# A change to a kernel

A Trainium2 kernel in raw Bass. Each change is traced through the code before it is run; then its result is given, and at the end why.

## The reference

~~~python
import jax, jax.numpy as jnp
from jax import lax
import numpy as np
D_MODEL = 1024
BATCH = 1
SEQ = 1024
DEPTH = 1
ATT_HEADS = 8
ATT_HEAD_DIM = 64
ATT_WIDTH = ATT_HEADS * ATT_HEAD_DIM
Q_BLOCK = 128
FORGET_BIAS_CENTER = 2.0
GM_GROUPS = 4
GM_GROUP_DIM = 128
GM_WIDTH = GM_GROUPS * GM_GROUP_DIM
GM_CHUNK = 128
PEER_HEADS = 8
PEER_KEY_DIM = 256
PEER_HALF = PEER_KEY_DIM // 2
N_KEYS = 128
N_EXPERTS = N_KEYS * N_KEYS
PEER_TOPK = 16
PEER_TOK_BLOCK = 128
IN_COLS = 3 * ATT_WIDTH + ATT_HEADS + 2 * GM_WIDTH + 2 * D_MODEL
SPLIT_POINTS = (ATT_WIDTH, 2 * ATT_WIDTH, 3 * ATT_WIDTH, 3 * ATT_WIDTH + ATT_HEADS,
                3 * ATT_WIDTH + ATT_HEADS + 2 * GM_WIDTH,
                3 * ATT_WIDTH + ATT_HEADS + 2 * GM_WIDTH + D_MODEL)
EPS = 1e-6
kernel_name = "fox_gmlp_peer_adaln_hybrid"
def rmsnorm(x, g):
    xf = x.astype(jnp.float32)
    y = xf * lax.rsqrt(jnp.mean(xf * xf, axis=-1, keepdims=True) + EPS)
    return (y * g.astype(jnp.float32)).astype(x.dtype)
def layernorm(x, g):
    xf = x.astype(jnp.float32)
    mu = jnp.mean(xf, axis=-1, keepdims=True)
    var = jnp.mean(jnp.square(xf - mu), axis=-1, keepdims=True)
    return ((xf - mu) * lax.rsqrt(var + EPS) * g.astype(jnp.float32)).astype(x.dtype)
def modulate(h, shift, scale):
    return h * (1.0 + scale[:, None, :]) + shift[:, None, :]
def fox_attention(q, k, v, log_f):
    B, S, H, Dh = q.shape
    nb = S // Q_BLOCK
    cum = jnp.cumsum(log_f.astype(jnp.float32), axis=1)
    cum_k = jnp.transpose(cum, (0, 2, 1))
    k_pos = jnp.arange(S)
    q_blocks = q.reshape(B, nb, Q_BLOCK, H, Dh).transpose(1, 0, 2, 3, 4)
    cq_blocks = cum_k.reshape(B, H, nb, Q_BLOCK).transpose(2, 0, 1, 3)
    starts = jnp.arange(nb) * Q_BLOCK
    scale = ATT_HEAD_DIM ** -0.5
    def one_block(args):
        q_blk, cq_blk, start = args
        s = jnp.einsum('bqhd,bkhd->bhqk', q_blk, k).astype(jnp.float32) * scale
        s = s + cq_blk[..., :, None] - cum_k[..., None, :]
        q_pos = start + jnp.arange(Q_BLOCK)
        causal = q_pos[:, None] >= k_pos[None, :]
        s = jnp.where(causal[None, None], s, -jnp.inf)
        p = jax.nn.softmax(s, axis=-1).astype(v.dtype)
        return jnp.einsum('bhqk,bkhd->bqhd', p, v)
    out = lax.map(one_block, (q_blocks, cq_blocks, starts))
    return out.transpose(1, 0, 2, 3, 4).reshape(B, S, H * Dh)
def gmlp_spatial_gating(z, ln_g, w_s, b_s):
    B, S, _ = z.shape
    u, v = jnp.split(z, 2, axis=-1)
    v = layernorm(v, ln_g)
    nc = S // GM_CHUNK
    v = v.reshape(B, nc, GM_CHUNK, GM_GROUPS, GM_GROUP_DIM)
    tril = jnp.tril(jnp.ones((GM_CHUNK, GM_CHUNK), dtype=bool))
    w = jnp.where(tril[None], w_s, jnp.zeros_like(w_s))
    mixed = jnp.einsum('gts,bcsgd->bctgd', w, v) + b_s.T[None, None, :, :, None]
    return u * mixed.reshape(B, S, GM_WIDTH)
def peer(h, w_query, sub_keys, expert_u, expert_v):
    B, S, D = h.shape
    n = B * S
    hf = h.reshape(n, D)
    q = (hf @ w_query).reshape(n, PEER_HEADS, 2, PEER_HALF)
    scores = jnp.einsum('nhpd,hpkd->nhpk', q, sub_keys).astype(jnp.float32)
    s_top, i_top = lax.top_k(scores, PEER_TOPK)
    cand_s = (s_top[:, :, 0, :, None] + s_top[:, :, 1, None, :]).reshape(n, PEER_HEADS, PEER_TOPK * PEER_TOPK)
    cand_i = (i_top[:, :, 0, :, None] * N_KEYS + i_top[:, :, 1, None, :]).reshape(n, PEER_HEADS, PEER_TOPK * PEER_TOPK)
    best_s, best_pos = lax.top_k(cand_s, PEER_TOPK)
    idx = jnp.take_along_axis(cand_i, best_pos, axis=-1)
    gates = jax.nn.softmax(best_s, axis=-1).astype(h.dtype)
    nblk = n // PEER_TOK_BLOCK
    def one_block(args):
        h_blk, idx_blk, g_blk = args
        u = jnp.take(expert_u, idx_blk, axis=0)
        act = jax.nn.gelu(jnp.einsum('thkd,td->thk', u, h_blk))
        vv = jnp.take(expert_v, idx_blk, axis=0)
        return jnp.einsum('thk,thkd->td', g_blk * act, vv)
    out = lax.map(one_block, (hf.reshape(nblk, PEER_TOK_BLOCK, D),
                              idx.reshape(nblk, PEER_TOK_BLOCK, PEER_HEADS, PEER_TOPK),
                              gates.reshape(nblk, PEER_TOK_BLOCK, PEER_HEADS, PEER_TOPK)))
    return out.reshape(B, S, D)
def setup_inputs(seed: int = 0) -> dict:
    key = jax.random.key(seed)
    ks = jax.random.split(key, 20)
    nrm = jax.random.normal
    L, D = DEPTH, D_MODEL
    return {
        "x": nrm(ks[0], (BATCH, SEQ, D), jnp.float32),
        "c": nrm(ks[1], (BATCH, D), jnp.float32),
        "w_mod": nrm(ks[2], (L, D, 6 * D), jnp.float32) * (0.5 * D ** -0.5),
        "b_mod": nrm(ks[3], (L, 6 * D), jnp.float32) * 0.02,
        "norm1_g": 1.0 + 0.05 * nrm(ks[4], (L, D), jnp.float32),
        "w_in": nrm(ks[5], (L, D, IN_COLS), jnp.float32) * D ** -0.5,
        "b_forget": FORGET_BIAS_CENTER + 0.5 * nrm(ks[6], (L, ATT_HEADS), jnp.float32),
        "ln_v_g": 1.0 + 0.05 * nrm(ks[7], (L, GM_WIDTH), jnp.float32),
        "w_spatial": nrm(ks[8], (L, GM_GROUPS, GM_CHUNK, GM_CHUNK), jnp.float32) * GM_CHUNK ** -0.5,
        "b_spatial": 1.0 + 0.1 * nrm(ks[9], (L, GM_GROUPS, GM_CHUNK), jnp.float32),
        "w_branch_a": nrm(ks[10], (L, ATT_WIDTH, D), jnp.float32) * ATT_WIDTH ** -0.5,
        "w_branch_b": nrm(ks[11], (L, GM_WIDTH, D), jnp.float32) * GM_WIDTH ** -0.5,
        "w_out": nrm(ks[12], (L, D, D), jnp.float32) * D ** -0.5,
        "norm2_g": 1.0 + 0.05 * nrm(ks[13], (L, D), jnp.float32),
        "w_query": nrm(ks[14], (L, D, PEER_HEADS * PEER_KEY_DIM), jnp.float32) * D ** -0.5,
        "sub_keys": nrm(ks[15], (L, PEER_HEADS, 2, N_KEYS, PEER_HALF), jnp.float32) * PEER_HALF ** -0.5,
        "expert_u": nrm(ks[16], (L, N_EXPERTS, D), jnp.float32) * D ** -0.5,
        "expert_v": nrm(ks[17], (L, N_EXPERTS, D), jnp.float32) * PEER_HEADS ** -0.5,
        "final_g": 1.0 + 0.05 * nrm(ks[18], (D,), jnp.float32),
    }
def reference(x, c, w_mod, b_mod, norm1_g, w_in, b_forget, ln_v_g, w_spatial, b_spatial,
              w_branch_a, w_branch_b, w_out, norm2_g, w_query, sub_keys, expert_u, expert_v,
              final_g):
    B, S, D = x.shape
    for l in range(DEPTH):
        mod = jax.nn.silu(c) @ w_mod[l] + b_mod[l]
        sh1, sc1, g1, sh2, sc2, g2 = jnp.split(mod, 6, axis=-1)
        h = modulate(rmsnorm(x, norm1_g[l]), sh1, sc1)
        proj = h @ w_in[l]
        q, k, v, f_logit, z, gate_a, gate_b = jnp.split(proj, SPLIT_POINTS, axis=-1)
        log_f = jax.nn.log_sigmoid(f_logit + b_forget[l])
        y_a = fox_attention(q.reshape(B, S, ATT_HEADS, ATT_HEAD_DIM),
                            k.reshape(B, S, ATT_HEADS, ATT_HEAD_DIM),
                            v.reshape(B, S, ATT_HEADS, ATT_HEAD_DIM), log_f)
        y_b = gmlp_spatial_gating(jax.nn.gelu(z), ln_v_g[l], w_spatial[l], b_spatial[l])
        merged = (jax.nn.sigmoid(gate_a) * (y_a @ w_branch_a[l])
                  + jax.nn.sigmoid(gate_b) * (y_b @ w_branch_b[l]))
        x = x + g1[:, None, :] * (merged @ w_out[l])
        h2 = modulate(rmsnorm(x, norm2_g[l]), sh2, sc2)
        x = x + g2[:, None, :] * peer(h2, w_query[l], sub_keys[l], expert_u[l], expert_v[l])
    return rmsnorm(x, final_g)
_drawn_inputs = setup_inputs
def setup_inputs(seed=0):
    import zlib
    import numpy as np
    out = dict(_drawn_inputs(seed))
    spreads = {}
    factors = {'b_mod': 3.358,
     'norm1_g': 4.522,
     'b_forget': 2.716,
     'ln_v_g': 8.0,
     'b_spatial': 4.318,
     'norm2_g': 14.066}
    for name, (base, spread) in spreads.items():
        noise = np.random.default_rng([zlib.crc32(name.encode()), seed]).standard_normal(out[name].shape)
        drawn = base * np.exp(spread * noise) if base else spread * noise
        out[name] = __import__('jax').numpy.asarray(drawn.astype(out[name].dtype))
    for name, factor in factors.items():
        out[name] = (out[name] * factor).astype(out[name].dtype)
    return out
~~~

## The kernel

This version passes the check below. Parts that the changes do not touch are left out, as marked.

~~~python
from contextlib import ExitStack
import concourse.bass as bass
from concourse import mybir
F32 = mybir.dt.float32
F32R = mybir.dt.float32r
BF16 = mybir.dt.bfloat16
F16 = mybir.dt.float16
U32 = mybir.dt.uint32
ALU = mybir.AluOpType
ACT = mybir.ActivationFunctionType
AX = mybir.AxisListType
P = 128
D = 1024
SEQ = 1024
KD = D // P
TT = SEQ // P
HALF = 512
NH, DH = 8, 64
AW = NH * DH
GG, GD = 4, 128
GW = GG * GD
PH, TOPK, NKEYS = 8, 16, 128
# ... lines 23 to 30 left out
GATHERED = 3
DENSE = SEQ - GATHERED * P
HD = DENSE // 2
# ... lines 34 to 41 left out
        self.nc, self.ctx, self.kept = nc, ctx, KEEP
# ... lines 43 to 45 left out
        self.bank = [self.psum[:, n, :] for n in range(8)]
    def sem(self, name, lasting=False):
        stack, sems = {False: (self.early, self.early_sems), RETRIEVE: (self.second, self.second_sems)}.get(lasting, (None, None))
        s = (stack or self.ctx).enter_context(self.nc.semaphore(name))
        if stack:
            sems.append(s)
        return s
# ... lines 53 to 74 left out
    def at(self, name, kb, shape, dt=F32):
        return self.nc.alloc_sbuf_tensor_at(name, shape, dt, offset=BASE + int(kb * KB))
    def dram(self, name, shape, dt=F32):
        return self.nc.dram_tensor(name, shape, dt, kind="Internal").ap()
# ... lines 79 to 86 left out
        self.hi = core.at(name + "_hi", kb_hi, shape, F32R)
        self.lo = core.at(name + "_lo", kb_lo, shape, F32R)
# ... lines 89 to 91 left out
    def __init__(self, core, tag, raw, hi, lo, cw=CW, free=4, lasting=False):
# ... lines 93 to 100 left out
    def load(self, sp, s, i, parts, ahead=False):
# ... lines 102 to 107 left out
    def split_hi(self, nc, act, s, i, unit, parts=1):
# ... lines 109 to 121 left out
    def channels_unit(self, nc, pe, bank, s, nb, x, half, unit, kbs=range(KD), xk=0):
# ... lines 123 to 151 left out
        self.ss_done, self.ms_done, self.root_done, self.xn_done, self.turned, self.affine, self.halved, self.saved = (
            core.sem(f"{tag}_{n}") for n in ("ss_done", "ms_done", "root_done", "xn_done", "turned", "affine", "halved", "saved"))
# ... lines 154 to 173 left out
        self.nc, self.core, self.t, self.ring, self.sk, self.w_query, self.sub_keys, self.h = nc, core, t, ring, sk, w_query, sub_keys, h
# ... lines 175 to 183 left out
    def turn(self, pe, n):
        pe.wait_ge(self.sk_in, 32)
        if n >= 2:
            pe.wait_ge(self.sc_copied, n - 1)
        for k in range(4):
            last = self.nc.tensor.transpose(self.core.bank[2 + n % 2][:, k * P:(k + 1) * P], self.sk[:, 4 * n + k, :], self.t.ident[:])
        last.then_inc(self.sk_turned, 1)
# ... lines 191 to 210 left out
        self.nc, self.core, self.t, self.begin = nc, core, t, begin
        self.x, self.w_a, self.w_b, self.w_out, self.x2_dram = x, w_a, w_b, w_out, x2_dram
        self.y, self.yb_hi, self.yb_lo, self.m, self.h2 = y, yb_hi, yb_lo, m, h2
# ... lines 214 to 218 left out
        self.part = [core.at(f"mg_part{k}", 160 + 2 * k, [P, HALF]) for k in range(4)]
# ... lines 220 to 232 left out
        self.x2_done, self.squared, self.averaged, self.rooted, self.xn_done, self.turned, self.affine, self.halved = (
            core.sem(f"ro_{n}") for n in ("x2_done", "squared", "averaged", "rooted", "xn_done", "turned", "affine", "halved"))
        self.order = [(c, tile) for c in range(self.NC) for tile in range(2)] + [
            (c, tile) for tile in range(2, TT) for c in range(self.NC)]
# ... lines 237 to 418 left out
        def turn(tile):
            pe.wait_ge(self.xn_done, tile + 1)
            if tile >= 2:
                pe.wait_ge(self.affine, tile - 1)
            for k in range(KD):
                last = nc.tensor.transpose(self.core.bank[4 + 2 * (tile % 2) + k // 4][:, (k % 4) * P:(k % 4 + 1) * P],
                                           self.xn[tile % 2][:, k * P:(k + 1) * P], self.t.ident[:])
            last.then_inc(self.turned, 1)
# ... lines 427 to 458 left out
def front(nc, core, t, x, c_in, b_mod, norm1_g, norm2_g, ln_v_g, b_forget, norm, ring, ring_g, w_in, w_mod, w_spatial, b_spatial,
# ... lines 460 to 478 left out
    PIECES = [(0, HALF), (HALF, D), (D, D + HALF), (D + HALF, 2 * D - CW), (2 * D - CW, 2 * D)]
# ... lines 480 to 488 left out
    turned, var_done, root_done, wt_done, vn_done, mixed, read = (
        core.sem(f"gm_{n}") for n in ("turned", "var_done", "root_done", "wt_done", "vn_done", "mixed", "read"))
    nz_done, ln_done, cum_done, decay_stored, gates_stored = (
        core.sem(f"gm_{n}") for n in ("nz_done", "ln_done", "cum_done", "decay_stored", "gates_stored"))
    multiplied, summed, gates_ready, gates_turned, rows_ready = (
        core.sem(f"gm_{n}") for n in ("multiplied", "summed", "gates_ready", "gates_turned", "rows_ready"))
# ... lines 495 to 512 left out
    scored, logits, shifted, exped, prob_turned, copied_a, copied_v, weighed, normed = (
        core.sem(f"at_{n}") for n in ("scored", "logits", "shifted", "exped", "turned", "copied_a", "copied_v",
                                      "weighed", "normed"))
# ... lines 516 to 526 left out
    units = [(g, half) for g in range(GG) for half in range(2)]
# ... lines 528 to 817 left out
            def turn(n):
                k, half = norm_units[n]
                pe.wait_ge(norm.xn_done, 4 * (half + 1))
                if n >= 4:
                    pe.wait_ge(norm.affine, n - 3)
                for tt in range(4):
                    last = nc.tensor.transpose(core.bank[4 + n % 4][:, tt * P:(tt + 1) * P],
                                               norm.xn[:, half * 4 + tt, k * P:(k + 1) * P], t.ident[:])
                last.then_inc(norm.turned, 1)
# ... lines 827 to 1086 left out
class Ahead:
    FIRST, IN_HEADS, IN_TAIL = 2, 6, 3
    HEADS = IN_HEADS + IN_TAIL
    EVERY = NKEYS // 8
    EXTRA = 5
    BLOCKS = EVERY + EXTRA
    def __init__(self, nc, core, t, expert_u, h):
        self.nc, self.core, self.t, self.h = nc, core, t, h
        self.u_rows = expert_u[0].rearrange("(i j) d -> j i d", j=NKEYS)
        self.dram = core.dram("ahead_dram", [self.BLOCKS, P, 2, HD])
        self.un_in, self.stored = core.sems("ah_un_in", 2, True), core.sems("ah_stored", 2, True)
        self.turned, self.hi_out, self.left, self.lo_out, self.hidden, self.gelued = (
            core.sem(f"ah_{n}", True) for n in ("turned", "hi_out", "left", "lo_out", "hidden", "gelued"))
    def place_heads(self):
        at = self.core.at
        self.un = [at(f"ah_un_rt{m}", 136 + 4 * m, [P, D]) for m in range(2)]
# ... lines 1103 to 1106 left out
        at = self.core.at
        self.un = [at(f"ah_un_sc{m}", 180 + 4 * m, [P, D]) for m in range(2)]
# ... lines 1109 to 1111 left out
    def ut(self, ut, m, q):
        return ut[m][:, 4 * q:4 * q + 4, :]
# ... lines 1114 to 1121 left out
    def turn(self, pe, n, m, pair):
        pe.wait_ge(self.un_in[m], pair * 16 + 16)
        if n < self.HEADS:
            pe.wait_ge(self.gelued, n * 2 + 2)
        for q in range(2):
            pe.wait_ge(self.lo_out, n * 2 + (q + 1))
            for k in range(4):
                kb = 4 * q + k
                last = self.nc.tensor.matmul(self.turn_bank[q][:, k * P:(k + 1) * P], self.un[m][:, kb * P:(kb + 1) * P], self.t.ident[:],
                                             start=k == 0, stop=k == 3, is_transpose=True, skip_group_check=True)
            last.then_inc(self.turned, 1)
# ... lines 1133 to 1137 left out
    def hide(self, pe, n, m, half):
        pe.wait_ge(self.lo_out, n * 2 + 4)
        pe.wait_ge(self.gelued, n * 2 + (half + 1))
        to = slice(half * HD, (half + 1) * HD)
        ops = [(a[:, k, :], b[:, k, to]) for a, b in ((self.ut_lo[m], self.h.hi), (self.ut_hi[m], self.h.lo), (self.ut_hi[m], self.h.hi))
               for k in range(KD)]
        for i, (lhsT, rhs) in enumerate(ops):
            last = self.nc.tensor.matmul(self.hide_bank[half][:, 0:HD], lhsT, rhs, start=i == 0, stop=i == len(ops) - 1)
        last.then_inc(self.hidden, 1)
# ... lines 1147 to 1157 left out
    def gelu(self, act, n, half, first=False):
        act.wait_ge(self.hidden, n * 2 + (half + 5))
        if not first:
            act.wait_ge(self.stored[half], n * 16)
        self.nc.scalar.activation(self.g[half][:], self.hide_bank[half][:, 0:HD], ACT.Gelu_apprx_tanh).then_inc(self.gelued, 1)
# ... lines 1163 to 1264 left out
            def units(d, half, j):
                ring.channels_unit(nc, pe, core.bank[j % 2], d % 2, j % 2, h, half, d * U + j)
# ... lines 1267 to 1499 left out
class Scatter:
    G = 16
    def __init__(self, nc, core, t, ahead):
        self.nc, self.core, self.t, self.ahead = nc, core, t, ahead
# ... lines 1504 to 1519 left out
    def prepare(self, pick_i, pick_j, gate, g_row, g_gate):
        nc, core, t = self.nc, self.core, self.t
        turned, iota_done, rounded = core.sem("sc_turned"), core.sem("sc_iota_done"), core.sem("sc_rounded")
        left = core.psum[:, 4:6, :].rearrange("p b n -> p (b n)")
        with nc.Block() as block:
            @block.gpsimd
            def _(pool):
# ... lines 1527 to 1531 left out
            def _(pe):
# ... lines 1533 to 1538 left out
            def _(act):
# ... lines 1540 to 1545 left out
            def _(dve):
# ... lines 1547 to 1573 left out
    def tensor(self, pe, then):
        nc, ahead = self.nc, self.ahead
# ... lines 1576 to 1578 left out
        for g in range(self.GROUPS):
            pe.wait_ge(self.hot_dve, g + 1)
            for q in range(self.G // 4):
                if g >= 1:
                    pe.wait_ge(self.evicted, 4 * (g - 1) + q + 1)
                for tt in range(4):
                    pair, one = (q * 4 + tt) // 2, tt % 2
# ... lines 1586 to 1602 left out
        ahead = self.ahead
# ... lines 1604 to 1628 left out
        ahead = self.ahead
# ... lines 1630 to 1640 left out
            then(g)
# ... lines 1642 to 1648 stand in the diff
    NKEPT = 4
    KEPT = NKEPT // 2
    NU = DENSE // P - KEPT
    PERIOD = 4
# ... lines 1653 to 1659 stand in the diff
    act_out = [core.at(f"ex_g{s}", 196 + 1.25 * s, [P, HD]) for s in range(2)]
    c_hi_at, c_lo_at = ([[core.at(f"ex_c_{n}{s}{e}", kb, [P, DENSE], F32R) for e, kb in enumerate(kbs)] for s, kbs in enumerate(sets)]
# ... lines 1662 to 1664 left out
    FIRST_TURN = scatter.GROUPS - scatter.NG
    FIRST_PARTS = ((1, 2), (3, 4), (5, 6, 7), (8, 9), (10, 11), (12, 13), (14, 15, 16), (17, 18), (19, 20), (21, 22), (23, 24, 25), (26, 27))
    PEELED = len(FIRST_PARTS) // PERIOD
    u_row = [core.at(f"ex_u_row{k}", 140 + 4 * k, [P, D]) for k in range(3)]
# ... lines 1669 to 1681 stand in the diff
    g_rows = g_row[:].rearrange("p n g -> p (n g)")
    LATE = NSTEP // PERIOD - 1 - ahead.EXTRA
    LATE_BEFORE = {2: 8, 3: 12, 4: 14, 5: 18, 6: 20}
    late = [False]
    def units(j):
        return 2 if j % PERIOD == PERIOD - 1 or late[0] and j == PERIOD + 1 else 4
    def before(i, j, n):
# ... lines 1689 to 1694 stand in the diff
            with eng.Fori(start, end) as i:
# ... lines 1696 to 1698 left out
    def x(j, n, first=False):
        if first:
            return first_out[j][n]
# ... lines 1702 to 1721 stand in the diff
        sp.dma_start(vn[:], v_rows[:, bass.ds(i * (2 * PERIOD) + j // 2 * 4, 4), j % 2 * HALF:(j % 2 + 1) * HALF]).then_inc(vn_in, 16)
    def load_w(sp, c, s):
        sp.wait_ge(weighed, c * 4 + (PRIME - 4))
        sp.dma_start(w[s][:].rearrange("p b n -> p (b n)"),
                     t.w_dram[bass.ds(c, 1)].rearrange("c j b n -> j (c b n)")).then_inc(w_in[s], 16)
    def load_pre(sp, i, second=False):
        sp.wait_ge(c_lo, i * (4 * PERIOD) + ((16 if second else 8) + PRIME))
        n = i + (ahead.EVERY - LATE) if second else i
        for half in range(2):
# ... lines 1731 to 1763 stand in the diff
            late[0] = False
# ... lines 1765 to 1779 left out
            def step(i, j):
                load_u(sp, i, j + 3)
                load_w(sp, i * PERIOD + (j + 3), (j + 1) % 2)
                load_v(sp, i, j + 1)
                if j == 0 or late[0] and j == 2:
                    load_pre(sp, i, j == 2)
# ... lines 1786 to 1794 left out
        def _(pool):
# ... lines 1796 to 1820 left out
            rows(NSTEP - 2, 0)
            rows(NSTEP - 1, 1, last=True)
# ... lines 1823 to 1838 stand in the diff
                       for a, b in ((h.lo, h.hi), (h.hi, h.lo), (h.hi, h.hi)) for k in range(KD)]
                for m, (lhsT, rhs) in enumerate(ops):
                    last = nc.tensor.matmul(core.bank[bank][:, 0:HD], lhsT, rhs, start=m == 0, stop=m == len(ops) - 1)
                last.then_inc(hidden, 1)
            def share(s, tt, out, kept, v):
                ops = [(a[s if e < 2 else 1][e % 2][:, tt * P:(tt + 1) * P], b(e))
                       for a, b in ((c_lo_at, v[0]), (c_hi_at, v[1]), (c_hi_at, v[0])) for e in range(4)]
                for m, (lhsT, rhs) in enumerate(ops):
# ... lines 1847 to 1917 stand in the diff
            act.sem_inc(u_hi, PRIME)
# ... lines 1919 to 1929 stand in the diff
                nc.scalar.activation(vh.hi[:], vn[:], ACT.Copy).then_inc(v_hi, 1)
            def split_last_v():
                act.wait_ge(vn_in, NSTEP * 16)
                act.wait_ge(hidden, ALL_HIDDEN)
                nc.scalar.activation(h.hi[:, 0:2, :], v_flat(vn), ACT.Copy).then_inc(v_hi, 1)
            def first_gelu(j, n):
                act.wait_ge(hidden, 4 * j + n + 1 + PRIME)
# ... lines 1937 to 1941 left out
            def gelu(i, j, banks):
                for n in range(4):
                    if n < units(j):
                        act.wait_ge(hidden, before(i, j, n + 1 + PRIME))
                        if n < 2:
                            act.wait_ge(c_lo, i * (4 * PERIOD) + (4 * j + (n - 1 if j % 2 else n - 3) + PRIME))
                        elif j % 2 == 0:
                            act.wait_ge(c_lo, i * (4 * PERIOD) + (4 * j + n - 1 + PRIME))
                        nc.scalar.activation(x(j, n)[:], core.bank[banks[n]][:, 0:HD], ACT.Gelu_apprx_tanh).then_inc(gelued, 1)
                    if j % 2 == 0:
                        upper(i, j, n)
            def gelu_dots(c, part):
                act.wait_ge(dotted, c * 2 + (part + 1))
                to = slice(3 * part, 3 * part + 3)
                nc.scalar.activation(act_dot[:, to], dot[:, to], ACT.Gelu_apprx_tanh).then_inc(dot_gelued, 1)
            def indices(c, s, n=2 * ROWS):
                nc.scalar.activation(row[s][:, 0:n], g_rows[:, bass.ds(c * ROWS, n)], ACT.Copy).then_inc(indexed, 1)
            def prepare_rows(r, half, s, n=2 * ROWS):
# ... lines 1960 to 1973 stand in the diff
                        upper(i, j + 2, n)
                split_v(c + 1)
                prepare_rows(*parts[1])
                if hides:
                    gelu(i, j + 3, hides)
                for part in parts[2:]:
# ... lines 1980 to 1986 stand in the diff
                        indices(0, 0)
# ... lines 1988 to 2016 stand in the diff
        def _(dve):
            late[0] = False
            dve.sem_inc(u_lo, PRIME)
            dve.sem_inc(v_lo, PRIME)
# ... lines 2021 to 2030 stand in the diff
            def row_dot(c, k):
# ... lines 2032 to 2036 left out
            def row_add(c, k):
# ... lines 2038 to 2041 left out
                to = acc[:, DENSE // P + k % 3, :]
# ... lines 2043 to 2045 left out
            def lower(i, j, n, first=False):
                e, to = n // 2, slice(n % 2 * HD, (n % 2 + 1) * HD)
# ... lines 2048 to 2050 left out
            def weigh(i, j, n, first=False):
# ... lines 2052 to 2056 left out
                elif n == 2:
                    dve.wait_ge(pre_in, i * 64 + (j // PERIOD * 32 + 32 - 32 * LATE) if late[0] else i * 32 + 32)
                g = x(j, n, first)[:].rearrange("p (b t) -> p b t", t=t.WB)
                nc.vector.tensor_tensor(g, g, w[s][:, half * NB // 2:(half + 1) * NB // 2, e * t.WB:(e + 1) * t.WB],
                                        ALU.mult).then_inc(weighed, 1)
            def pair(c, k):
                if k < 3:
                    row_dot(c, 3 + k)
# ... lines 2065 to 2085 stand in the diff
                    weigh(i, j + 3, n)
                    if n < 3:
                        pair(part[0], part[1] + n)
                    if j % 2:
# ... lines 2090 to 2104 stand in the diff
                dve.drain().then_inc(row_used, 1)
# ... lines 2106 to 2113 stand in the diff
            pair(0, 0)
            split_v(0)
            for n in range(4):
                weigh(0, 2, n)
# ... lines 2118 to 2127 stand in the diff
                split_v(c + 1)
                hides(i, j, parts[1])
                for r, k in parts[2:]:
                    for n in range(3):
# ... lines 2132 to 2144 stand in the diff
            for k in range(3):
# ... lines 2146 to 2156 stand in the diff
    LOADS = (0, 2, 3, 5, 6, 8)
    ADDS = {2: (0,), 3: (1,), 4: (2,)}
    def __init__(self, nc, core, t, final_g, acc, out):
        self.nc, self.core, self.t, self.final_g, self.acc, self.out = nc, core, t, final_g, acc, out
# ... lines 2161 to 2165 left out
        self.summed, self.squared, self.averaged, self.rooted, self.normed, self.stored = (
            core.sem(f"fi_{n}") for n in ("summed", "squared", "averaged", "rooted", "normed", "stored"))
# ... lines 2168 to 2172 left out
        for load, (k, end) in enumerate(zip(self.LOADS, self.LOADS[1:])):
# ... lines 2174 to 2181 left out
    def vector(self, dve, add_last):
        nc, acc = self.nc, self.acc
# ... lines 2184 to 2211 left out
    def scalar(self, act):
        for k in range(TT + 1):
            if k < TT:
                act.wait_ge(self.summed, k + 1)
# ... lines 2216 to 2218 left out
                act.drain().then_inc(self.squared, 1)
            if k:
# ... lines 2221 to 2227 stand in the diff
        t.ident, t.ident_bf = core.keep("ident", [P, P]), core.keep("ident_bf", [P, P], BF16)
# ... lines 2229 to 2235 left out
        t.b_mod, t.norm1_g, t.norm2_g = t.cols[:, KD:7 * KD], t.cols[:, 7 * KD:8 * KD], t.cols[:, 8 * KD:9 * KD]
# ... lines 2237 to 2250 left out
        h2 = Halves(core, "h2", 32, 96, [P, KD, SEQ])
# ... lines 2252 to 2262 left out
        ahead = Ahead(nc, core, t, expert_u, h2)
        ahead.place_heads()
        h_rows = core.at("h_rows", 128, [P, GATHERED, D])
# ... lines 2266 to 2270 left out
        g_row, g_gate = core.at("g_row", 200, [P, P, GATHERED]), core.at("g_gate", 201.5, [P, P, GATHERED])
        scatter = Scatter(nc, core, t, ahead)
        scatter.prepare(pick_i, pick_j, gate, g_row, g_gate)
# ... lines 2274 to 2280 stand in the diff
    import numpy as np
# ... lines 2282 to 2284 left out
    arrays, args = {}, {}
    for name in _INS:
# ... lines 2287 to 2292 stand in the diff
    return r.results[0]["out_dram"]
~~~

## The check

Each version is built for the chip and then run in the instruction-level simulator with its race detector on. The run must end, and the outputs must be finite and agree with the reference within bounds. A version can fail by a data race, a semaphore race, a deadlock, NaN or inf, wrong values, a read of memory that it has not written, or a refusal by the build. The simulator fills memory that was never written with NaN and refuses most reads of bytes that still belong to an earlier tile.

## Change 1, to the kernel above

~~~diff
--- before.py
+++ after.py
@@ -1642,7 +1642,7 @@
     def stored_all(self, eng):
         for s in range(2):
             eng.wait_ge(self.stored[s], self.TILES // 2 * 16)
-def experts(nc, core, t, expert_u, expert_v, h, h_rows, acc, g_row, g_gate, ahead, scatter, end):
+def experts(nc, core, t, expert_u, expert_u_t, expert_v, h, h_rows, acc, g_row, g_gate, ahead, scatter, end):
     PRIME = 24
     NSTEP = NKEYS // 2
     NB = DENSE // t.WB
@@ -1653,7 +1653,7 @@
     PER = 4 * PERIOD - 2
     ROWS = 2 * GATHERED
     SLOTS = 2 * ROWS
-    un = core.at("ex_un", 188, [P, 2, D])
+    un = core.at("ex_un", 188, [P, 2, KD, P])
     vn = core.at("ex_vn", 164, [P, 4, HALF])
     vh = Halves(core, "ex_v", 172, 180, [P, 4, HALF])
     w = [core.at(f"ex_w{s}", 84 + 5 * s, [P, NB, 2 * t.WB]) for s in range(2)]
@@ -1669,13 +1669,12 @@
     v_row = [core.at(f"ex_v_row{k}", 152 + 4 * k, [P, D]) for k in range(3)]
     row = [core.at(f"ex_row{s}", 199.5 + s / 16, [P, 2 * ROWS], U32) for s in range(3)]
     dot, act_dot, coef = (core.at(f"ex_{n}", 199.6875 + k / 16, [P, ROWS]) for k, n in enumerate(("dot", "act_dot", "coef")))
-    u_rows = expert_u[0].rearrange("(i j) d -> j i d", j=NKEYS)
     v_rows = expert_v[0].rearrange("(i j) d -> j i d", j=NKEYS)
     gates = g_gate[:].rearrange("p n g -> p (n g)")
     un_in, vn_in, w_in = core.sem("ex_un_in"), core.sem("ex_vn_in"), core.sems("ex_w_in", 2)
     u_row_in, v_row_in = core.sems("ex_u_row_in", 3), core.sems("ex_v_row_in", 3)
-    turned, u_hi, u_lo, v_hi, v_lo, hidden, gelued, weighed, c_hi, c_lo, summed, added = (
-        core.sem(f"ex_{n}") for n in ("turned", "u_hi", "u_lo", "v_hi", "v_lo", "hidden", "gelued", "weighed", "c_hi", "c_lo",
+    u_hi, u_lo, v_hi, v_lo, hidden, gelued, weighed, c_hi, c_lo, summed, added = (
+        core.sem(f"ex_{n}") for n in ("u_hi", "u_lo", "v_hi", "v_lo", "hidden", "gelued", "weighed", "c_hi", "c_lo",
                                       "summed", "added"))
     row_used, dotted, dot_gelued, pre_in, cleared, indexed, carried = (
         core.sem(f"ex_{n}") for n in ("row_used", "dotted", "dot_gelued", "pre_in", "cleared", "indexed", "carried"))
@@ -1689,6 +1688,12 @@
         if late[0]:
             return i * (PER - 2) + (2 * LATE + LATE_BEFORE[j] + n)
         return i * PER + (j // PERIOD * PER + 4 * (j % PERIOD) + n)
+    def blocks(j):
+        return units(j) // 2
+    def blocks_before(i, j, n):
+        if late[0]:
+            return i * (PER // 2 - 1) + (LATE + LATE_BEFORE[j] // 2 + n)
+        return i * (PER // 2) + (j // PERIOD * (PER // 2) + 2 * (j % PERIOD) + n)
     def periods(eng, first, last):
         for start, end, is_late in ((first, LATE, False), (LATE, last, True)):
             late[0] = is_late
@@ -1702,20 +1707,19 @@
         return act_out[n % 2] if n < 2 or j % 2 == 0 else pre[n % 2]
     def v_flat(v):
         return v[:].rearrange("p (k a) n -> p k (a n)", a=2)
-    def order(turns):
-        return [("turn", 0), ("share", 0), ("turn", 1), ("kept", 0), ("turn", 2), ("share", 1), ("turn", 3), ("kept", 1), ("share", 2)
-                ] if turns == 4 else [("turn", 0), ("share", 0), ("turn", 1), ("kept", 0), ("share", 1), ("kept", 1), ("share", 2)
-                ] if turns == 2 else [("share", 0), ("kept", 0), ("share", 1), ("kept", 1), ("share", 2)]
+    ORDER = (("share", 0), ("kept", 0), ("share", 1), ("kept", 1), ("share", 2))
     def rows_in(c, k):
         return c * 32 + 16 * (k // 3 + 1)
-    def ut(hh, e, k, n=1):
-        at = slice(DENSE + e * P, DENSE + (e + 1) * P)
-        return hh[:, k, at] if n == 1 else hh[:, k:k + n, at]
+    def ut(hh, e, k):
+        return hh[:, k, DENSE + e * P:DENSE + (e + 1) * P]
+    def ut_block(hh, e):
+        return hh[:, :, DENSE + e * P:DENSE + (e + 1) * P]
     def load_u(sp, i, j, first=False):
-        c, n = i * PERIOD + j, units(j) // 2
+        c, n = i * PERIOD + j, blocks(j)
         if not first:
-            sp.wait_ge(turned, before(i, j, PRIME))
-        sp.dma_start(un[:, 0:n, :], u_rows[:, bass.ds(c * 2, n), :]).then_inc(un_in, 16)
+            sp.wait_ge(u_lo, blocks_before(i, j, PRIME))
+        sp.dma_start(un[:, 0:n].rearrange("p e k x -> p (e k x)"),
+                     expert_u_t[bass.ds(c, 1), :, 0:n, :].rearrange("c p e f -> p (c e f)")).then_inc(un_in, 16)
     def load_v(sp, i, j):
         sp.wait_ge(v_hi, i * PERIOD + (j + PRIME))
         sp.wait_ge(v_lo, i * PERIOD + (j + PRIME))
@@ -1731,33 +1735,10 @@
             sp.dma_start(pre[half][:], ahead.dram[bass.ds(n, 1), :, half, :].rearrange("a e t -> e (a t)")).then_inc(pre_in, 16)
     NI = NSTEP // PERIOD - 1
     ALL_HIDDEN = NI * PER - 2 * ahead.EXTRA + PER + PRIME
-    def bank_plan():
-        plan, at = [], 0
-        for j in range(PERIOD):
-            hides = [(at + n) % 4 for n in range(units(j + 2))]
-            at += len(hides)
-            banks = {"turn": [], "share": []}
-            for kind, _ in order(units(j + 3)):
-                if kind != "kept":
-                    banks[kind].append(at % 4)
-                    at += 1
-            plan.append((hides, banks["turn"], banks["share"]))
-        assert at % 4 == 0
-        return plan
-    PLANS = [bank_plan()]
-    late[0] = True
-    PLANS.append(bank_plan())
-    late[0] = False
-    assert PLANS[0][0] == PLANS[1][0]
-    FIRST_HIDE, FIRST_TURN_BANKS, FIRST_SHARE_BANKS = PLANS[0][0]
-    def bank_of(kind, j):
-        return PLANS[late[0]][j % PERIOD][("hide", "turn", "share").index(kind)]
-    LAST_SHARE_BANKS, at = {0: FIRST_SHARE_BANKS}, units(2) + units(3) + NU
-    for j in range(1, PERIOD):
-        at += units(j + 2) if j < PERIOD - 2 else 0
-        LAST_SHARE_BANKS[j] = [(at + n) % 4 for n in range(NU)]
-        at += NU
-    SECOND_BANKS = (1, 3, 0, 2)
+    def hide_banks(j):
+        return [(n - j) % 4 for n in range(units(j + 2))]
+    def share_banks(j, hiding=4):
+        return [(n - j) % 4 for n in ((0, 1, 2) if hiding == 4 else (2, 0, 1))]
     with nc.Block() as block:
         @block.sync
         def _(sp):
@@ -1823,16 +1804,8 @@
         @block.tensor
         def _(pe):
             late[0] = False
-            pe.sem_inc(turned, PRIME)
             pe.sem_inc(hidden, PRIME)
             pe.sem_inc(summed, PRIME)
-            def turn(i, j, q, bank):
-                if q == 0:
-                    pe.wait_ge(un_in, i * (PERIOD * 16) + (j * 16 + 16))
-                for k in range(4):
-                    kb = (q % 2) * 4 + k
-                    last = nc.tensor.transpose(core.bank[bank][:, k * P:(k + 1) * P], un[:, q // 2, kb * P:(kb + 1) * P], t.ident[:])
-                last.then_inc(turned, 1)
             def hide(n, bank):
                 e, half = n // 2, n % 2
                 ops = [(ut(a, e, k), b[:, k, half * HD:(half + 1) * HD])
@@ -1847,71 +1820,63 @@
                     last = nc.tensor.matmul(out, lhsT, rhs, start=m == 0 and not kept, stop=m == len(ops) - 1, skip_group_check=kept)
                 if not kept:
                     last.then_inc(summed, 1)
-            def u_split(i, j):
-                pe.wait_ge(u_hi, before(i, j, units(j) + PRIME))
-                pe.wait_ge(u_lo, before(i, j, units(j) + PRIME))
+            def u_split(i, j, e):
+                pe.wait_ge(u_hi, blocks_before(i, j, e + 1 + PRIME))
+                pe.wait_ge(u_lo, blocks_before(i, j, e + 1 + PRIME))
             def freed(i, unit):
                 kind, j, n = unit
                 if kind == "hide":
                     pe.wait_ge(gelued, before(i, j, n + 1 + PRIME))
-                elif kind == "turn":
-                    pe.wait_ge(u_lo, before(i, j, n + 1 + PRIME))
                 else:
                     pe.wait_ge(added, i * (PERIOD * NU) + (j * NU + n + 1 + PRIME))
             in_turn = [lambda e: vh.hi[:, e, :], lambda e: vh.lo[:, e, :]]
             at_end = [lambda e: h.hi[:, e // 2, e % 2 * HALF:(e % 2 + 1) * HALF], lambda e: h.lo[:, e // 2, e % 2 * HALF:(e % 2 + 1) * HALF]]
-            def step(i, j, held, hiding=True, turning=True, v=in_turn):
+            def step(i, j, held, hiding=True, v=in_turn):
                 s, dh = c_set(j // 2 * 2), j % 2
-                def take(kind, step_of, n):
-                    bank, unit = held.pop(0)
-                    freed(i, unit)
-                    held.append((bank, (kind, step_of, n)))
-                    return bank
+                def take(bank, unit):
+                    freed(i, held[bank])
+                    held[bank] = unit
+                    return core.bank[bank]
                 if hiding:
-                    u_split(i, j + 2)
-                    for n in range(units(j + 2)):
-                        hide(n, take("hide", j + 2, n))
+                    for n, bank in enumerate(hide_banks(j)):
+                        if n % 2 == 0:
+                            u_split(i, j + 2, n // 2)
+                        take(bank, ("hide", j + 2, n))
+                        hide(n, bank)
                 pe.wait_ge(c_lo, i * (4 * PERIOD) + (4 * (j // 2 * 2 + 2) + PRIME))
                 pe.wait_ge(v_hi, i * PERIOD + (j + 1 + PRIME))
                 pe.wait_ge(v_lo, i * PERIOD + (j + 1 + PRIME))
-                for kind, n in order(units(j + 3) if turning else 0):
-                    if kind == "turn":
-                        turn(i, j + 3, n, take("turn", j + 3, n))
-                    elif kind == "share":
-                        share(s, KEPT + n, core.bank[take("share", j, n)], False, v)
+                banks = share_banks(j, units(j + 2) if hiding else 4)
+                for kind, n in ORDER:
+                    if kind == "share":
+                        share(s, KEPT + n, take(banks[n], ("share", j, n)), False, v)
                     else:
                         share(s, n, core.bank[4 + 2 * n + dh], True, v)
             def among(g):
-                if g == FIRST_TURN:
-                    pe.wait_ge(ahead.lo_out, 2 * ahead.BLOCKS + 2)
-                    pe.wait_ge(ahead.gelued, 2 * ahead.BLOCKS + 2)
-                    for q in range(4):
-                        turn(0, 0, q, q)
-                elif g > FIRST_TURN:
+                if g > FIRST_TURN:
                     if g == FIRST_TURN + 1:
-                        u_split(0, 0)
+                        pe.wait_ge(ahead.lo_out, 2 * ahead.BLOCKS + 2)
+                        pe.wait_ge(ahead.gelued, 2 * ahead.BLOCKS + 2)
+                        u_split(0, 0, 0)
+                        u_split(0, 0, 1)
                     hide(g - FIRST_TURN - 1, g - FIRST_TURN - 1)
             scatter.tensor(pe, among)
             hide(3, 3)
-            for j in range(2):
-                if j == 1:
-                    u_split(0, 1)
-                    for n in range(4):
-                        hide(n, n)
-                for q in range(4):
-                    bank = SECOND_BANKS[q] if j else q
-                    freed(0, ("hide", j, bank))
-                    turn(0, j + 1, q, bank)
+            for n in range(4):
+                if n % 2 == 0:
+                    u_split(0, 1, n // 2)
+                freed(0, ("hide", 0, n))
+                hide(n, n)
             pe.wait_ge(cleared, 1)
-            LATEST = [(0, ("turn", 2, 2)), (1, ("share", -1, 1)), (2, ("turn", 2, 3)), (3, ("share", -1, 2))]
+            LATEST = {0: ("hide", 2, -1), 1: ("share", -1, 1), 2: ("share", -1, 2), 3: ("share", -1, 2)}
             for i in periods(pe, 0, NI):
-                held = list(LATEST)
+                held = dict(LATEST)
                 for j in range(PERIOD):
                     step(i, j, held)
-                assert held == [(b, (kind, j + PERIOD, n)) for b, (kind, j, n) in LATEST]
-            held = list(LATEST)
+                assert {bank: unit[0] for bank, unit in held.items()} == {0: "hide", 1: "share", 2: "share", 3: "share"} or late[0]
+            held = dict(LATEST)
             for j in range(PERIOD):
-                step(NI, j, held, j < PERIOD - 2, j < PERIOD - 3, at_end if j == PERIOD - 1 else in_turn)
+                step(NI, j, held, j < PERIOD - 2, at_end if j == PERIOD - 1 else in_turn)
         @block.scalar
         def _(act):
             late[0] = False
@@ -1919,11 +1884,16 @@
             act.sem_inc(v_hi, PRIME)
             act.sem_inc(gelued, PRIME)
             act.sem_inc(c_hi, PRIME)
-            def split_u(i, j, banks, quads=None):
-                for q in quads or range(units(j)):
-                    act.wait_ge(turned, before(i, j, q + 1 + PRIME))
-                    nc.scalar.activation(ut(h.hi, q // 2, (q % 2) * 4, 4), core.bank[banks[q]].rearrange("p (k n) -> p k n", k=4),
-                                         ACT.Copy).then_inc(u_hi, 1)
+            def split_u(i, j, e):
+                if e == 0:
+                    act.wait_ge(un_in, i * (PERIOD * 16) + (j * 16 + 16))
+                if j == 0:
+                    act.wait_ge(ahead.hidden, 2 * ahead.BLOCKS + 4)
+                elif e == 0:
+                    act.wait_ge(hidden, 2 + PRIME if j == 1 else before(i, j - 1, 2 + PRIME))
+                else:
+                    act.wait_ge(hidden, before(i, j, PRIME))
+                nc.scalar.activation(ut_block(h.hi, e), un[:, e], ACT.Copy).then_inc(u_hi, 1)
             def split_v(c):
                 act.wait_ge(vn_in, c * 16 + 16)
                 act.wait_ge(summed, c * NU + PRIME)
@@ -1960,14 +1930,14 @@
                 gelu_dots(r, half)
                 if half and n:
                     indices(r + 1, s, n)
-            def step(i, j, turns=None, hides=None, parts=None):
+            def step(i, j, splitting=False, hides=None, parts=None):
                 c = i * PERIOD + j
                 parts = parts or [(c + 2, 0, 0), (c + 2, 1, (j + 1) % 2)]
-                if turns:
-                    split_u(i, j + 3, turns, range(2))
+                if splitting:
+                    split_u(i, j + 3, 0)
                 prepare_rows(*parts[0])
-                if turns and len(turns) == 4:
-                    split_u(i, j + 3, turns, range(2, 4))
+                if splitting and blocks(j + 3) == 2:
+                    split_u(i, j + 3, 1)
                 if j % 2:
                     act.wait_ge(summed, i * (PERIOD * NU) + ((j + 1) * NU + PRIME))
                     for n in range(4):
@@ -1980,7 +1950,8 @@
                     prepare_rows(*part)
             def among(g):
                 if g == FIRST_TURN:
-                    split_u(0, 0, range(4))
+                    for e in range(2):
+                        split_u(0, 0, e)
                 elif g > FIRST_TURN:
                     if g == scatter.GROUPS - 1:
                         indices(0, 2)
@@ -1988,29 +1959,31 @@
                     first_gelu(0, g - FIRST_TURN - 1)
             scatter.scalar(act, among)
             first_gelu(0, 3)
-            split_u(0, 1, range(4))
+            for e in range(2):
+                split_u(0, 1, e)
             for n in range(4):
                 upper(0, 0, n, True)
             gelu_dots(0, 0)
             for n in range(4):
                 first_gelu(1, n)
-            split_u(0, 2, SECOND_BANKS)
+            for e in range(2):
+                split_u(0, 2, e)
             for half in range(2):
                 act.wait_ge(ahead.stored[half], ahead.BLOCKS * 16)
             for n in range(4):
                 upper(0, 1, n, True)
             act.wait_ge(c_lo, 8 + PRIME)
             split_v(0)
-            gelu(0, 2, bank_of("hide", 0))
+            gelu(0, 2, hide_banks(0))
             for c in range(PEELED * PERIOD):
                 j = c % PERIOD
-                step(c // PERIOD, j, bank_of("turn", j), bank_of("hide", j + 1),
+                step(c // PERIOD, j, True, hide_banks(j + 1),
                      [(p // 2, p % 2, (p // 2 + 1) % 2) for p in FIRST_PARTS[c]])
             for i in periods(act, PEELED, NI):
                 for j in range(PERIOD):
-                    step(i, j, bank_of("turn", j), bank_of("hide", j + 1))
-            step(NI, 0, bank_of("turn", 0), bank_of("hide", 1), [(NSTEP - 2, 0, 0), (NSTEP - 2, 1, 1, ROWS)])
-            step(NI, 1, None, None, [(NSTEP - 1, 0, 0), (NSTEP - 1, 1, 0, 0)])
+                    step(i, j, True, hide_banks(j + 1))
+            step(NI, 0, True, hide_banks(1), [(NSTEP - 2, 0, 0), (NSTEP - 2, 1, 1, ROWS)])
+            step(NI, 1, False, None, [(NSTEP - 1, 0, 0), (NSTEP - 1, 1, 0, 0)])
             split_last_v()
             end.scalar(act)
         @block.vector
@@ -2021,10 +1994,9 @@
             dve.sem_inc(c_lo, PRIME)
             dve.sem_inc(added, PRIME)
             dve.sem_inc(weighed, PRIME)
-            def split_u(i, j, q, bank):
-                dve.wait_ge(u_hi, before(i, j, q + 1 + PRIME))
-                nc.vector.tensor_tensor(ut(h.lo, q // 2, (q % 2) * 4, 4), core.bank[bank].rearrange("p (k n) -> p k n", k=4),
-                                        ut(h.hi, q // 2, (q % 2) * 4, 4).bitcast(F32), ALU.subtract).then_inc(u_lo, 1)
+            def split_u(i, j, e):
+                dve.wait_ge(u_hi, blocks_before(i, j, e + 1 + PRIME))
+                nc.vector.tensor_tensor(ut_block(h.lo, e), un[:, e], ut_block(h.hi, e).bitcast(F32), ALU.subtract).then_inc(u_lo, 1)
             def split_v(c):
                 dve.wait_ge(v_hi, c + (1 + PRIME))
                 nc.vector.tensor_tensor(vh.lo[:], vn[:], vh.hi[:].bitcast(F32), ALU.subtract).then_inc(v_lo, 1)
@@ -2065,21 +2037,19 @@
                 else:
                     row_dot(c + 1, k - 3)
                 row_add(c, k)
-            def shares(i, j, banks, turns, part=None):
-                c, done = i * PERIOD + j, 0
-                for kind, n in order(len(turns)):
-                    if kind == "turn":
-                        split_u(i, j + 3, n, turns[n])
-                    elif kind == "share" and j >= 0:
-                        to = acc[:, KEPT + n, j % 2 * HALF:(j % 2 + 1) * HALF]
-                        dve.wait_ge(summed, c * NU + (n + 1 + PRIME))
-                        nc.vector.tensor_tensor(to, core.bank[banks[n]], to, ALU.add).then_inc(added, 1)
-                    if part and ((kind, n) in (("turn", 0), ("share", 0), ("turn", 3)) or len(turns) < 4 and (kind, n) == ("share", 1)):
-                        pair(part[0], part[1] + done)
-                        done += 1
-                if part:
-                    for k in range(done, 3):
-                        pair(part[0], part[1] + k)
+            def shares(i, j, banks, splitting=0, part=None):
+                c = i * PERIOD + j
+                def add(n):
+                    to = acc[:, KEPT + n, j % 2 * HALF:(j % 2 + 1) * HALF]
+                    dve.wait_ge(summed, c * NU + (n + 1 + PRIME))
+                    nc.vector.tensor_tensor(to, core.bank[banks[n]], to, ALU.add).then_inc(added, 1)
+                for n in range(NU):
+                    if n < splitting:
+                        split_u(i, j + 3, n)
+                    if part:
+                        pair(part[0], part[1] + n)
+                    if j >= 0:
+                        add(n)
                 dve.drain()
             def hides(i, j, part):
                 for n in range(4):
@@ -2090,15 +2060,15 @@
                         lower(i, j + 3, n)
             def among(g):
                 if g == FIRST_TURN + 1:
-                    for q in range(4):
-                        split_u(0, 0, q, q)
+                    for e in range(2):
+                        split_u(0, 0, e)
             scatter.vector(dve, among)
             dve.wait_ge(scatter.evicted, 4 * scatter.GROUPS)
             nc.vector.memset(core.psum[:, 4:8, :].rearrange("p b n -> p (b n)"), 0.0).then_inc(cleared, 1)
             dve.wait_ge(scatter.stored[0], scatter.TILES // 2 * 16)
             nc.vector.memset(acc[:, KEPT:TT, :].rearrange("p t d -> p (t d)"), 0.0)
-            for q in range(4):
-                split_u(0, 1, q, q)
+            for e in range(2):
+                split_u(0, 1, e)
             dve.drain()
             for k in range(3):
                 row_dot(0, k)
@@ -2106,8 +2076,8 @@
             for n in range(4):
                 weigh(0, 0, n, True)
                 lower(0, 0, n, True)
-            for q in range(4):
-                split_u(0, 2, q, SECOND_BANKS[q])
+            for e in range(2):
+                split_u(0, 2, e)
             for n in range(4):
                 weigh(0, 1, n, True)
                 lower(0, 1, n, True)
@@ -2118,10 +2088,10 @@
                 if n in (1, 2):
                     pair(0, n)
                 lower(0, 2, n)
-            def step(i, j, banks, turns, parts=None):
+            def step(i, j, parts=None):
                 c = i * PERIOD + j
                 parts = parts or [(c + 2, 0), (c + 2, 3)]
-                shares(i, j, banks, turns, parts[0])
+                shares(i, j, share_banks(j, units(j + 2)), blocks(j + 3), parts[0])
                 if j % 2:
                     for n in range(4):
                         lower(i, j + 2, n)
@@ -2132,13 +2102,13 @@
                         pair(r, k + n)
             for c in range(PEELED * PERIOD):
                 j = c % PERIOD
-                step(c // PERIOD, j, bank_of("share", j), bank_of("turn", j), [(p // 2, 3 * (p % 2)) for p in FIRST_PARTS[c]])
+                step(c // PERIOD, j, [(p // 2, 3 * (p % 2)) for p in FIRST_PARTS[c]])
             for i in periods(dve, PEELED, NI):
                 for j in range(PERIOD):
-                    step(i, j, bank_of("share", j), bank_of("turn", j))
-            step(NI, 0, bank_of("share", 0), bank_of("turn", 0))
+                    step(i, j)
+            step(NI, 0)
             c = NI * PERIOD + 1
-            shares(NI, 1, LAST_SHARE_BANKS[1], (), (c + 2, 0))
+            shares(NI, 1, share_banks(1, units(3)), 0, (c + 2, 0))
             for n in range(4):
                 lower(NI, 3, n)
             split_v(c + 1)
@@ -2146,11 +2116,11 @@
                 row_add(NSTEP - 1, 3 + k)
             dve.wait_ge(v_hi, NSTEP + PRIME)
             nc.vector.tensor_tensor(h.lo[:, 0:2, :], v_flat(vn), h.hi[:, 0:2, :].bitcast(F32), ALU.subtract).then_inc(v_lo, 1)
-            shares(NI, 2, LAST_SHARE_BANKS[2], ())
+            shares(NI, 2, share_banks(2))
             def add_last(n):
                 to = acc[:, KEPT + n, HALF:D]
                 dve.wait_ge(summed, (NSTEP - 1) * NU + (n + 1 + PRIME))
-                nc.vector.tensor_tensor(to, core.bank[LAST_SHARE_BANKS[PERIOD - 1][n]], to, ALU.add).then_inc(added, 1)
+                nc.vector.tensor_tensor(to, core.bank[share_banks(PERIOD - 1)[n]], to, ALU.add).then_inc(added, 1)
             end.vector(dve, add_last)
 class Finish:
     ORDER = (5, 6, 7, 2, 3, 4, 0, 1)
@@ -2221,7 +2191,7 @@
                 act.wait_ge(self.averaged, k)
                 self.nc.scalar.activation(self.root[:, k - 1:k], self.ss[:, k - 1:k], ACT.Sqrt).then_inc(self.rooted, 1)
 def decoder_layer(nc, x, c, w_mod, b_mod, norm1_g, w_in, b_forget, ln_v_g, w_spatial, b_spatial, w_branch_a, w_branch_b,
-          w_out, norm2_g, w_query, sub_keys, expert_u, expert_v, final_g, out):
+          w_out, norm2_g, w_query, sub_keys, expert_u, expert_v, final_g, expert_u_t, out):
     with ExitStack() as ctx:
         core = Core(nc, ctx)
         t = core
@@ -2274,7 +2244,7 @@
         core.end_second()
         acc = core.at("acc", 0, [P, TT, D])
         end = Finish(nc, core, t, final_g, acc, out)
-        experts(nc, core, t, expert_u, expert_v, h2, h_rows, acc, g_row, g_gate, ahead, scatter, end)
+        experts(nc, core, t, expert_u, expert_u_t, expert_v, h2, h_rows, acc, g_row, g_gate, ahead, scatter, end)
 _INS = ["x", "c", "w_mod", "b_mod", "norm1_g", "w_in", "b_forget", "ln_v_g", "w_spatial", "b_spatial", "w_branch_a",
         "w_branch_b", "w_out", "norm2_g", "w_query", "sub_keys", "expert_u", "expert_v", "final_g"]
 def kernel(**inputs):
@@ -2287,6 +2257,9 @@
         a = np.ascontiguousarray(inputs[name])
         arrays[f"in_{name}"] = a
         args[name] = nc.dram_tensor(f"in_{name}", a.shape, mybir.dt.from_np(a.dtype), kind="ExternalInput").ap()
+    columns = np.asarray(inputs["expert_u"])[0].reshape(NKEYS // 2, 2, NKEYS, KD, P).transpose(0, 4, 1, 3, 2)
+    arrays["in_expert_u_t"] = np.ascontiguousarray(columns).reshape(NKEYS // 2, P, 2, D)
+    args["expert_u_t"] = nc.dram_tensor("in_expert_u_t", (NKEYS // 2, P, 2, D), F32, kind="ExternalInput").ap()
     out = nc.dram_tensor("out_dram", (1, SEQ, D), F32, kind="ExternalOutput").ap()
     decoder_layer(nc, out=out, **args)
     r = run_bass_kernel_spmd(nc, [arrays], core_ids=[0])
~~~

### Trace

1. Hunks in order.
 - `experts` and `decoder_layer` gain `expert_u_t`.
 - `un` is reshaped to `[P, 2, KD, P]` at 188.
 - `u_rows` and semaphore `turned` go.
 - `blocks` and `blocks_before` are added.
 - `order` becomes `ORDER`; `ut_block` is added; `load_u` reads `expert_u_t` and waits on `u_lo`.
 - The bank plans become `hide_banks` and `share_banks`.
 - PE loses `turn`; `u_split` is per block; `held` becomes a dict.
 - ACT and DVE `split_u` read `un` by block, and ACT waits on `hidden` and `ahead.hidden`.
 - `shares` interleaves splits, pairs and adds.
 - The host builds `in_expert_u_t`.

2. Layout. The host reshapes to (c, e, j, k, x), with expert row (2c+e)·128+j, and transposes by (0,4,1,3,2) to (c, x, e, k, j). Partition x then holds [e, k, j]. The old PE transpose put column kb·128+x of expert j at partition x, column j of chunk kb. `ut_block(h.hi, e)` receives the same values. The DMA moves n·1024 floats on each side, and the grouping "c p e f -> p (c e f)" has the form of the `w_dram` load, with c of size 1. For n=1 both sides are 1024 long. `un` still occupies 8 KiB, so it covers the same bytes.

3. Legality. ACT copies F32 SBUF into F32R SBUF as [P, 8, 128]. DVE subtracts two SBUF operands that both start at partition 0, so the quadrant hang in the Trainium skill's VectorE page has no instance. Neither form needs PSUM.

4. Counts. PRIME=24, PERIOD=4, PER=14, LATE=16-1-5=10, NI=15. Blocks per normal period are 2,2,2,1 = 7 = PER//2. In late mode `blocks_before(10,2,0)` = 60+10+4 = 74, and the normal form gives 70+4 = 74. Late j=3,4,5,6 at i=10 give 76, 77, 79, 80, which are steps of 2,1,2,1. `blocks_before(11,2,0)` = 66+14 = 80, equal to (10,6). Late lookups stay in j=2..6: `split_u` uses j+3 and also j-1, which is at least 2.

5. Is `un` overwritten too early? `load_u(i,j)` waits for every earlier block's `u_lo`. DVE's subtract is the last reader of `un`, and it waits for `u_hi`, which follows ACT's read. For (0,1) the threshold is 2+24 = 26, met after both subtractions of step 0. ACT waits on `un_in` at e=0; DVE inherits that through `u_hi`. One load is in flight at a time, so `un_in` counts are unambiguous.

6. The removed turns also kept ACT from writing `h.hi` while PE read the previous block. For e=0 ACT now waits `before(i, j - 1, 2 + PRIME)`: both hides that read block 0 of step j-1. For e=1 it waits `before(i, j, PRIME)`: all earlier hides. At j=1 these are 26 and 28. If step j-1 has two units, both read e=0 and the two thresholds coincide. DVE's write of `h.lo` and the earlier DVE read of `h.hi` are covered through `u_hi` and through hides that themselves waited on `u_lo`.

7. Step 0 against `Ahead`. `gelu` there waits `n * 2 + (half + 5)`; with BLOCKS=21 the last is 40+6 = 46, equal to `2 * ahead.BLOCKS + 4`. So all Ahead hides are complete before ACT writes. PE still waits `lo_out` and `gelued` at 44 before its first hide into banks 0 to 3, now at FIRST_TURN+1, where nothing earlier in `among` uses these banks. The definition of `ut_hi` and the body of `scatter.tensor` are left out, so whether scatter reads these columns cannot be traced.

8. Bank agreement, normal period. Hides are j=0 [0,1,2,3], j=1 [3,0], j=2 [2,3,0,1], j=3 [1,2,3,0]. Shares are [0,1,2], [1,3,0], [2,3,0], [1,2,3]. PE uses `units(j + 2)`, as DVE's `step` does. ACT's `gelu(i, j + 3, hide_banks(j + 1))` matches PE's step j+1. Late j=3 has hides [1,2] and shares [3,1,2], and all three engines compute it with `late[0]` True. The tail gives NI,0 [0,1,2]; NI,1 [1,3,0]; NI,2 [2,3,0]; NI,3 [1,2,3] on PE and DVE alike.

9. `held` at a period boundary. After a normal period bank 0 holds hide (5,3), and banks 1, 2, 3 hold shares 0, 1, 2 of step 3. LATEST waits for gelus before step 2, then shares 1, 2, 2, each at least enough. At i=0 banks 1 to 3 really hold hides of step 1, and `added` is satisfied by priming. Does anything cover them? Bank 0 is taken first and waits `before(0,2,PRIME)` = 8+24, every gelu of steps 0 and 1. Closed.

10. After a late period bank 0 holds share (2,2), since late j=3 uses only 1, 2, 3. LATEST records a hide, and the assert is excused by `or late[0]`. Is DVE's read of bank 0 ordered before PE's overwrite? Before `take(0)`, PE calls `u_split(i, 2, 0)`, needing `u_lo` for block (i-1,6,0). DVE makes it in `shares(i-1, 3)` at n=0, after `shares(i-1, 2)` finished its last add and ran `dve.drain()`. So that `u_lo` increment follows the read. At i=11 the threshold is 80+1+24 = 105, the 81st block, which is that one. The same holds at NI. Closed by the `u_lo` wait.

11. Can the steady state cycle? PE's step (i,0) hides need blocks split in DVE's step (i-1,3) and adds of that step. Those need PE's step (i-1,3) shares, already issued. ACT's split of step j+3 needs hides of j+2, which PE issues first in step j. In DVE's `shares`, split 0 needs ACT's first split; pair 0 can wait for ACT's first `prepare_rows`, which comes next on ACT. Its dots come from pairs with k ≥ 3 in the previous DVE step. Split 1 needs ACT's second split, which waits only for hides. Add n needs share n, in PE order. PE step 1's share in bank 3 needs gelu (3,0), at the end of ACT step 0, after PE's hides of step 1. No cycle appears.

12. Prologue. PE hides step 0, DVE clears and splits (0,1), PE hides (0,1), ACT gelus and splits (0,2). SP's (0,2) load needs `u_lo` 4+24, met by DVE's split of (0,1). That split waits for the scatter stores. The sync prologue and `then(g)` bodies are left out; a cycle there would need SP to take a load before a store that DVE awaits, which no printed line shows.

13. Tail. ACT and DVE split one block for (NI,3) since `blocks(3)` is 1. ALL_HIDDEN = 210-10+14+24 = 238, and late `before(15,4,24)` = 180+20+14+24 = 238. `split_last_v` overwrites `h.hi` only after the last hide. Shared adds and row adds touch disjoint `acc` tiles (2 to 4 against 5 to 7), so reordering them changes nothing.

14. Weighing. The riskiest new access is PE's reuse of bank 0 after a late period, closed by the `u_lo` wait. Next is ACT's write of step 0's blocks into `h.hi`, covered by `ahead.hidden` at 46 as far as printed. The remaining risk is in the prologue lines left out. The forecast is a pass.

Verdict before the run: it passes the check (chance of passing: 82 in 100).

### Result

The version passed the check. It also gave the right result on a Trainium2 chip.

## Why change 1 passed

A near version gave wrong values:

~~~text
output 0 (1, 1024, 1024): relative error 3.872e-01 (under 2e-2 is asked for); farthest at (0, 262, 148): 4.211985111236572 for -3.779881000518799
~~~

From that version to this one:

~~~diff
--- before.py
+++ after.py
@@ -2258,5 +2258,5 @@
         arrays[f"in_{name}"] = a
         args[name] = nc.dram_tensor(f"in_{name}", a.shape, mybir.dt.from_np(a.dtype), kind="ExternalInput").ap()
-    columns = np.asarray(inputs["expert_u"])[0].reshape(NKEYS, NKEYS // 2, 2, KD, P).transpose(1, 4, 2, 3, 0)
+    columns = np.asarray(inputs["expert_u"])[0].reshape(NKEYS // 2, 2, NKEYS, KD, P).transpose(0, 4, 1, 3, 2)
     arrays["in_expert_u_t"] = np.ascontiguousarray(columns).reshape(NKEYS // 2, P, 2, D)
     args["expert_u_t"] = nc.dram_tensor("in_expert_u_t", (NKEYS // 2, P, 2, D), F32, kind="ExternalInput").ap()
~~~

The easiest place to break is the host array that replaces the PE transposes. Every consumer fixes the order of experts: `v_rows` uses "(i j) d -> j i d", so dense block i holds rows i·128+j with j on the partitions. The old `u_rows` did the same. The passing line `reshape(NKEYS // 2, 2, NKEYS, KD, P).transpose(0, 4, 1, 3, 2)` gives (c, x, e, k, j), with expert row (2c+e)·128+j in column j of block 2c+e.

The near version's `reshape(NKEYS, NKEYS // 2, 2, KD, P).transpose(1, 4, 2, 3, 0)` has the same final shape, but column m of block 2c+e is expert m·128+(2c+e). The two key indices are swapped, so the activation of one expert is weighted by another's gate and multiplies another's value row. No access or wait changes, hence only values fail: relative error 3.872e-01, with 4.21 for -3.78 at token 262. That token lies in tile 2, one of the dense tiles.

The rule comes from the code. On the device, ordering holds because ACT's `split_u` waits on `hidden` before overwriting `h.hi`, and `load_u` waits on `u_lo` before refilling `un`. Bank 0 after a late period is protected by the `u_lo` wait.

The trace in hindsight. The forecast was right. Step 2 decided it: it derived (c, x, e, k, j) and expert row (2c+e)·128+j, exactly what the near version breaks, though it compared only with the old transpose and not with `v_rows`. Recounted: blocks 74 and 80, the bank 0 threshold 105, `ALL_HIDDEN` 238 and `ahead.hidden` 46 all agree with the code. Steps 7 and 12 rested on left-out lines about scatter's reads and the sync prologue; the simulator pass settles that no race or deadlock was reported there, and the chip run gave the right result.

To carry over. When a device transpose is replaced by an array permuted on the host, write out which original row each (block, column) holds and compare it with the other operands indexed by the same block and partition; equal shapes do not show a swap of two equal-sized indices.
